# A change to a kernel

A Trainium2 kernel in raw Bass. Each change is traced through the code before it is run; then its result is given, and at the end why.

## The inputs

From the reference program:

~~~python
D_MODEL = 1024
BATCH = 1
SEQ = 256
DEPTH = 2
D_MIX = D_MODEL
W_GROUP = D_MIX // 4
HEAD_DIM = 64
ROT_DIM = HEAD_DIM // 4
ROPE_THETA = 500000.0
Q_BLOCK = 128
EPS = 1e-6
DSA_HEADS = W_GROUP // HEAD_DIM
IDX_HEADS = 8
IDX_DIM = 32
IDX_ROT = IDX_DIM // 4
DSA_TOPK = 256
NSA_HEADS = W_GROUP // HEAD_DIM
CMP_LEN = 32
CMP_STRIDE = 16
SLC_BLOCK = 64
SLC_TOPN = 16
WINDOW = 512
CONV_WIDTH = 3
POOL_GROUPS = 4
POOL_WINDOWS = (2, 4, 8, 16)
POOL_CH = W_GROUP // POOL_GROUPS
D_IN = sum(w for _, w in IN_SPLITS)
take_rows = jax.vmap(lambda a, i: a[i])
GRID_W = 64
CTX_LEN = 256
D_FF = 2816
GLA_HEADS = 4
GLA_DK = 64
GLA_DV = 128
GLA_QK = GLA_HEADS * GLA_DK
GLA_V = GLA_HEADS * GLA_DV
GLA_RANK = 16
GLA_TAU = 16.0
GLA_CHUNK = 64
MLA_HEADS = 4
MLA_D_NOPE = 128
MLA_D_ROPE = 64
MLA_D_V = 128
MLA_D_CQ = 384
MLA_D_CKV = 128
MLA_SCALE = (MLA_D_NOPE + MLA_D_ROPE) ** -0.5
NA_HEADS = 16
NA_HEAD_DIM = 64
NA_KH = 8
NA_KW = 16
ROPE_BASE = 10000.0
N_EVEN = (DEPTH + 1) // 2
def setup_inputs(seed=0):
    out = dict(first_inputs(seed))
    for name, value in second_inputs(seed + 1).items():
        if name != "x":
            out[name + "_2"] = value
    return out
def setup_inputs(seed=0):
    import zlib
    import numpy as np
    out = dict(_drawn_inputs(seed))
    spreads = {}
    factors = {'pe_cmp': 8.0,
     'gla_wg2_b_2': 2.948,
     'gla_norm_g_2': 8.0,
     'mla_q_norm_g_2': 8.0,
     'mla_kv_norm_g_2': 8.0,
     'na_rpb_2': 5.028}
    for name, (base, spread) in spreads.items():
        noise = np.random.default_rng([zlib.crc32(name.encode()), seed]).standard_normal(out[name].shape)
        drawn = base * np.exp(spread * noise) if base else spread * noise
        out[name] = __import__('jax').numpy.asarray(drawn.astype(out[name].dtype))
    for name, factor in factors.items():
        out[name] = (out[name] * factor).astype(out[name].dtype)
    return out
~~~

## The kernel

This version passes the check below. Parts that the changes do not touch are left out, as marked.

~~~python
from contextlib import ExitStack
import numpy as np
import concourse.bass as bass
from concourse import mybir
F32 = mybir.dt.float32
F32R = mybir.dt.float32r
ALU = mybir.AluOpType
ACT = mybir.ActivationFunctionType
AX = mybir.AxisListType.X
P = 128
D = 1024
KT = D // P
T = 256
DEPTH = 2
EPS = 1e-6
HD = 64
DFF = 2816
FH = DFF // P // 2
ALPHA = (2 * DEPTH) ** 0.25
TOPK = T // 4
NCMP = (T - 32) // 16 + 1
GC = 64
MLA_SCALE = 192.0 ** -0.5
# ... lines 24 to 39 left out
    after = {}
    for u in range(-1, 8):
        after[u] = []
# ... lines 43 to 111 left out
C2, C2_N = columns([("ropeM", 2 * T), ("gmask", 2 * P), ("reset", 2 * T)])
# ... lines 113 to 115 left out
class Idx:
# ... lines 117 to 124 left out
    def turn(self):
        return BANKED[self.base] // RING
# ... lines 127 to 137 left out
def build(nc, a):
# ... lines 139 to 144 left out
    with ctx:
# ... lines 146 to 157 left out
        X = fixed("X", [P, KT, 2 * T])
        xh = fixed("xh", [P, KT, 2 * T], F32R)
        xl = fixed("xl", [P, KT, 2 * T], F32R)
# ... lines 161 to 167 left out
        tiny = fixed("tiny", [P, 144])
# ... lines 169 to 171 left out
        ends = {}
        def phase(spec):
            out, o = {}, arena0
            for name, shape, *dt in spec:
                n = (int(np.prod(shape[1:])) * 4 + 31) // 32 * 32
                out[name] = nc.alloc_sbuf_tensor_at(name, shape, dt[0] if dt else F32, offset=o)
                o += n
                ends[name] = o
            assert o <= limit, (spec[0][0], o - limit)
            return out
        def cst(name, tab=None, at=None):
            at, tab = at or CONST, tab or const
            o, n = at[name]
            return tab[:, o:o + n]
        def vcol(name, i, n=1):
            o, _ = VEC[name]
            return vec[:, o + i:o + i + n]
        ident, ones = cst("ident"), cst("ones")
        PS = ctx.enter_context(nc.psum_tensor("PS", [P, 8, 512], F32))
# ... lines 191 to 196 left out
        chunk_used, cond_in, cond_ready = sig("chunk_used"), sig("cond_in"), sig("cond_ready")
# ... lines 198 to 200 left out
        b1 = phase([("CZ", [P, KT, 64]), ("TR", [P, 512]), ("c1", [P, C1_N]), ("MIX", [P, 8, T]), ("SM", [P, 2, 4, T]),
# ... lines 202 to 204 left out
        ff = phase([("HH", [P, FH, 2 * T], F32R), ("HL", [P, FH, 2 * T], F32R), ("SQ", [P, KT, 2 * T]),
                    ("HF", [P, 2, 2 * T]), ("SI", [P, 2, 2 * T]), ("NRM", [P, 4, 2 * T]), ("CBR", [P, 2, D])])
        assert ends["W2"] <= ends["NRM"]
        ev = phase([("c2", [P, C2_N]), ("Q", [P, 2, 2 * T]), ("K", [P, 2, 2 * T]), ("LK", [P, 2, 2 * T]),
# ... lines 209 to 216 stand in the diff
                    ("NV", [P, 4, 1024]), ("NP", [P, 4, 512]), ("NPT", [P, 4, 512])])
        def turns_of(name):
            n = next(r[1] for r in RUNS if r[0] == name)
            turns = (n - (START[name] + n == NSLABS)) // 4
            return turns if turns >= 2 else 0
        def runs_of(eng, name, step):
# ... lines 223 to 242 left out
        def split_hi(act, i, n):
            act.wait_ge(slab_full[i.slot], i.count(16, 16 * (i.turn + 1)))
            if i.base >= FIRST_LEN:
                act.wait_ge(slab_used, i.count(4, i.base - 1))
            act.activation(high(i)[:, 0:n], raw[:, i.slot, 0:n], ACT.Copy).then_inc(hi_done, 1)
        def split_lo(eng, i, n, who="dve"):
            eng.wait_ge(hi_done, i.count(4, HI[i.base] + 1))
            eng.tensor_tensor(low(i)[:, 0:n], raw[:, i.slot, 0:n], high(i)[:, 0:n].bitcast(F32),
                              ALU.subtract).then_inc(lo_done[who], 1)
# ... lines 252 to 270 left out
        def product(pe, out, i, tiles, rows=slice(0, P), ready=None):
            hi, rest_ = high(i), low(i)
# ... lines 273 to 326 left out
            def after(self, ins):
                self.n += 1
                ins.then_inc(self.sem, 1)
                self.eng.wait_ge(self.sem, self.n)
# ... lines 331 to 333 left out
        def inverse_root(ch, dve, out, ins):
            roots["dve"] += 1
            ins.then_inc(on["var_ready"], 1)
            dve.wait_ge(on["root_done"], roots["dve"])
            ch.after(dve.reciprocal(out, out))
        def act_root(act, out):
            roots["act"] += 1
            act.wait_ge(on["var_ready"], roots["act"])
            act.activation(out, out, ACT.Sqrt).then_inc(on["root_done"], 1)
        def bc(ap, n):
            return ap.unsqueeze(1).broadcast_to([ap.shape[0], n, ap.shape[1]])
# ... lines 345 to 353 left out
        ccol = lambda name: cst(name, c1, C1)
        def keys_of(u):
            kind, blk = UNITS[u]
# ... lines 357 to 367 stand in the diff
        ADA = ff["SQ"][:, :, :].rearrange("p (s a) n -> p s (a n)", s=CHUNK_RING)
        CBR = ff["CBR"]
        @block.sync
# ... lines 371 to 410 left out
        c2 = ev["c2"]
        W = ev["W"]
# ... lines 413 to 415 left out
        OA_ = ev["OA"]
        LOGS = (work(G_), OA_[:, 0:2, :])
        SUMS = (work(B_), OA_[:, 2:4, :])
# ... lines 419 to 425 stand in the diff
                s0 = START["eout" if m == 1 else "oout"]
                return [(Idx(s0 + n), slice(2 * n, 2 * n + 2)) for n in range(4)]
            s0 = START["ffo{1}{0}1".format(*FFN_STAGES[m])]
            return [(Idx(s0 + k), slice(k, k + 1)) for k in range(KT)]
        EARLY = {m: 6 if m in (1, 4) else 7 for m in range(6)}
        SQUARES = np.cumsum([0] + [5 if m in (1, 4) else KT for m in range(6)]).tolist()
        def hidden_before(m, half):
            return ([0, 2, 3, 5].index(m) * 2 + half) * FH
# ... lines 434 to 439 left out
        def act_modulate(act, m):
            for k in range(KT):
                act.wait_ge(on["x_chunk"], KT * m + k + 1)
                if k:
                    for cols, scale, shift in modulations(m):
                        mm = act.activation(SQ[:, k, cols], X[:, k, cols], ACT.Identity, bias=shift(k), scale=scale(k))
                    mm.then_inc(on["v_act"], 1)
                    act.wait_ge(on["v_act"], (KT - 1) * m + k)
# ... lines 448 to 453 left out
        def act_scale(act, m):
            act.wait_ge(on["xm_lo"], KT * (m + 1))
            act.activation(X[:, :, 0:WIDTH[m]], X[:, :, 0:WIDTH[m]], ACT.Copy, scale=ALPHA).then_inc(on["x_scaled"], 1)
# ... lines 457 to 550 left out
                dve.tensor_tensor(X[:, k, 0:n], X[:, k, 0:n], PS[:, 4, 0:n], ALU.subtract).then_inc(on["x_centred"], 1)
# ... lines 552 to 556 left out
            dve.tensor_scalar(mu, PS[:, 5, 0:nt], 1.0 / D, None, ALU.mult).then_inc(on["row_ready"], 1)
# ... lines 558 to 561 left out
            dve.tensor_scalar(var, var, 0.0, EPS, ALU.max, ALU.add).then_inc(on["var_ready"], 1)
# ... lines 563 to 638 left out
        def dve_ffn(dve, ch, m):
            l, f, j, n = FFN_STAGES[m]
            for half in range(2):
                h0 = hidden_before(m, half)
                def hidden(i, k):
# ... lines 644 to 657 left out
                    dve.tensor_tensor(hl, hf, hh.bitcast(F32), ALU.subtract).then_inc(on["h_lo"], 1)
# ... lines 659 to 669 left out
                if half and m in CHUNKS_END:
                    dve.wait_ge(chunk_used, CHUNKS_END[m])
                    for g in {0: (1, 2), 2: (3, 4), 3: (5,)}[m]:
                        cols = mod_columns(g)
                        o = VEC["adab"][0] + 24 * g
                        ch.after(dve.tensor_tensor(cols, cols, bl(vec[:, o:o + 24], 2), ALU.add))
# ... lines 676 to 793 stand in the diff
            act_modulate(act, 1)
            s0 = START["even"]
            def act_gate_logs(d):
                act.wait_ge(on["z_in"], d + 1)
                ch.after(act.activation(work(T1), work(T1), ACT.Exp))
                act.activation(work(T1), work(T1), ACT.Ln, bias=1.0).then_inc(on["z_ln"], 1)
            def act_gate_exps(d):
# ... lines 801 to 806 left out
                act.activation(work(QBS[d]), SUMS[d], ACT.Exp).then_inc(on["ge_done"], 1)
                act.activation(work(G_), LOGS[d], ACT.Exp)
                act.activation(tiny[:, o + 32:o + 48], tiny[:, o:o + 16], ACT.Exp).then_inc(on["ge_done"], 1)
# ... lines 810 to 813 left out
            for k in range(9):
# ... lines 815 to 820 left out
                if k == 5:
                    act.wait_ge(drained[1 - i.par], (i.d - 1) // 2 + 1)
                    act.activation(ml["VM"][:, :, :], ev["CQ"][:, :, :], ACT.Square).then_inc(on["cq_sq"], 1)
# ... lines 824 to 834 left out
            act.wait_ge(on["cq_ready"], 1)
            act.activation(CH, ev["CQ"][:, :, :], ACT.Copy).then_inc(on["cq_hi"], 1)
# ... lines 837 to 839 left out
            act.activation(ev["OA"][:, :, :], PS[:, 0:4, :], ACT.Copy).then_inc(on["oa_done"], 1)
            turned_keys(1)
            act.wait_ge(on["oa_done"], 2)
            act.activation(W[:, 0:4, :], ev["OA"][:, :, :], ACT.Square).then_inc(on["gq_sq"], 1)
            for k in range(7):
# ... lines 845 to 854 stand in the diff
            for i, chunks in last_slabs(m):
                dense(pe, i, 2, KT, xh, xl, 0, WIDTH[m], first_done=on["half_out"] if chunks.stop == KT else None)
            pe_sums(pe, m)
        def pe_even(pe):
            s0 = START["even"]
            def gate_inputs(d):
                o, _ = SML["wg2"]
                for ft in range(2):
                    r = slice(32 * d, 32 * d + 16)
                    mm = pe.matmul(PS[:, 4 + ft, :], sml[r, o + ft * P:o + (ft + 1) * P], ev["LK"][r, 0, :], start=True, stop=True)
                mm.then_inc(on["z_out"], 1)
            def turn_keys(d):
                pe.wait_ge(on["kq_ready"], d + 1)
                for ft in range(2):
                    for tt in range(4):
                        mm = pe.transpose(PS[:, 4 + ft, tt * P:(tt + 1) * P], W[:, 2 * G_ + ft, tt * P:(tt + 1) * P], ident)
                mm.then_inc(on["kd_t"], 1)
            for k in range(9):
                i = Idx(s0 + k)
                if k in (5, 6):
                    token_major(pe, i, 4, 256, xh, xl, KT)
                elif k == 0:
                    dense_pair(pe, i, 2 * T, KT)
                elif k > 1:
                    dense(pe, i, 2, KT, xh, xl, 0, 2 * T)
# ... lines 880 to 885 stand in the diff
                    pe.wait_ge(on["cq_sq"], 1)
                    for t in range(4):
                        for c in range(4):
                            at = t + 4 * (c // 3)
                            mm = pe.matmul(PS[:, 6, at:at + 1], ml["VM"][:, c, t * P:(t + 1) * P], ones[:, 0:1],
                                           start=c % 3 == 0, stop=c >= 2)
                    mm.then_inc(on["cq_sum"], 1)
                if k == 6:
                    pe.wait_ge(on["cq_rstd"], 1)
# ... lines 895 to 898 left out
                    mm.then_inc(on["cq_rows"], 1)
# ... lines 900 to 903 left out
            for d in range(2):
# ... lines 905 to 908 left out
                pe.wait_ge(on["qk_ready"], d + 1)
# ... lines 910 to 915 left out
                if d == 0:
                    pe.wait_ge(on["cq_ready"], 1)
                for c in ORDER[d][:7]:
                    cp, tt = c % 2, c // 2
                    rows = slice(cp * HD, cp * HD + HD)
# ... lines 921 to 933 left out
                pe.wait_ge(on["qb_ready"], d + 1)
# ... lines 935 to 942 left out
            pe.wait_ge(on["cq_lo"], 1)
            for k in range(3):
                dense(pe, Idx(START["uq"] + k), 2, 3, CH, CL, 0, 2 * T)
                if k == 0:
                    pe.wait_ge(on["gq_sq"], 1)
# ... lines 948 to 950 left out
                    mm.then_inc(on["gq_sum"], 1)
                if k == 2:
                    pe.wait_ge(on["gq_rstd"], 1)
                    for h in range(4):
                        for t in range(4):
                            o = 104 + 4 * h + t
                            mm = pe.matmul(PS[:, 4 + h, t * P:(t + 1) * P], tiny[:, o:o + 1].broadcast_to([P, P]), ident, start=True, stop=True)
                    mm.then_inc(on["gq_rows"], 1)
            for k in range(4):
                i = Idx(START["ukv"] + k)
                if k < 2:
                    slab_begin(pe, i)
                    for c in range(2):
                        mm = product(pe, PS[:, 2 * i.par + c, :], i, [(c * P, CH[:, 3, :], CL[:, 3, :])])
# ... lines 965 to 980 stand in the diff
            S, OA, CQ = ev["S"], ev["OA"], ev["CQ"]
            chunks = lambda t: t.rearrange("p f (c t) -> p (f c) t", t=GC)
            def gate_input(d):
                dve.wait_ge(on["z_out"], d + 1)
                for ft in range(2):
                    mm = dve.tensor_scalar(LOGS[d][:, ft, :], PS[:, 4 + ft, :], vcol("bg", 2 * d + ft), None, ALU.add)
# ... lines 987 to 992 left out
            def gate_sums(d):
# ... lines 994 to 1011 left out
                dve.tensor_tensor(g, bl(tot, GC), b, ALU.subtract).then_inc(on["ge_in"], 1)
                dve.wait_ge(on["ge_in"], 2 * d + 2)
            def gate_products(d):
                dve.wait_ge(on["ge_done"], 2 * d + 2)
                dve.tensor_tensor(work(G_), work(G_), ev["K"][:, :, :], ALU.mult).then_inc(on["kq_ready"], 1)
                dve.tensor_tensor(work(QE), work(QE), ev["Q"][:, :, :], ALU.mult)
                dve.tensor_tensor(work(KE), work(KE), ev["K"][:, :, :], ALU.mult).then_inc(on["qk_ready"], 1)
                dve.tensor_tensor(work(QBS[d]), work(QBS[d]), ev["Q"][:, :, :], ALU.mult).then_inc(on["qb_ready"], 1)
            for k in range(9):
                i = Idx(s0 + k)
                dve_ahead(dve, i)
                if k < 7:
# ... lines 1024 to 1026 left out
                    elif k in (1, 2):
                        mm = dve.tensor_copy(ev["K" if k == 1 else "LK"][:, :, :], banks(i, 2 * T))
                    elif k in (5, 6):
                        mm = dve.tensor_copy(ev["V"][:, :, 256 * (k - 5):256 * (k - 4)],
                                             banks(i, 512).rearrange("p a (b n) -> p (a b) n", b=2))
                    else:
                        mm = dve.tensor_copy(CQ[:, 2 * (k - 3):2 * (k - 3) + 2, :], banks(i, 2 * T))
                    mm.then_inc(drained[i.par], 1)
                if k == 3:
                    gate_input(0)
# ... lines 1037 to 1042 stand in the diff
                    dve.tensor_scalar(tiny[:, 108:112], PS[:, 6, 4:8], 1.0 / P, EPS, ALU.mult, ALU.add).then_inc(on["var_ready"], 1)
                    roots["dve"] += 1
                    gate_products(0)
                    dve.wait_ge(on["root_done"], roots["dve"])
                    dve.reciprocal(tiny[:, 104:112], tiny[:, 104:112]).then_inc(on["cq_rstd"], 1)
                if k == 6:
                    gate_input(1)
                if k == 7:
                    dve.wait_ge(on["cq_rows"], 1)
# ... lines 1052 to 1055 left out
                    mm.then_inc(on["cq_ready"], 1)
                    gate_sums(1)
            for d in range(2):
# ... lines 1059 to 1064 left out
                for n, c in enumerate(ORDER[d][:7]):
                    cp, tt = c % 2, c // 2
# ... lines 1067 to 1079 left out
                if d == 0:
                    gate_products(1)
                    dve.wait_ge(on["cq_hi"], 1)
                    dve.tensor_tensor(CL, CQ[:, :, :], CH.bitcast(F32), ALU.subtract).then_inc(on["cq_lo"], 1)
            dve.wait_ge(on["og_out"], 2)
            dve.tensor_tensor(OA[:, :, :], OA[:, :, :], PS[:, 0:4, :], ALU.add).then_inc(on["oa_done"], 1)
            dve.wait_ge(on["oa_done"], 2)
            QN, VM = ml["QN"], ml["VM"]
            for k in range(7):
# ... lines 1089 to 1094 left out
                    mm = dve.tensor_copy(ml["QR"][:, :, :], banks(i, 2 * T))
                elif k < 5:
                    mm = dve.tensor_copy(ml["KN"][:, 2 * (k - 3):2 * (k - 3) + 2, :], banks(i, 2 * T))
                else:
                    mm = dve.tensor_copy(VM[:, :, 256 * (k - 5):256 * (k - 4)],
                                         banks(i, 512).rearrange("p a (b n) -> p (a b) n", b=2))
                mm.then_inc(drained[i.par], 1)
                if k == 0:
                    dve.wait_ge(on["gq_sum"], 1)
                    dve.tensor_scalar(tiny[:, 104:120], PS[:, 4, 0:16], 1.0 / P, EPS, ALU.mult, ALU.add).then_inc(on["var_ready"], 1)
                    roots["dve"] += 1
                if k == 1:
                    dve.wait_ge(on["root_done"], roots["dve"])
# ... lines 1108 to 1131 stand in the diff
                act_ahead(act, i)
                act_squares(act, m, i, chunks)
            act_end(act, m)
        def dve_out(dve, ch, m, l, name):
            dve.wait_ge(on["x_scaled"], m + 1)
            for k in range(4):
                i = Idx(START[name] + k)
                dve_ahead(dve, i)
                for c in range(2):
                    if k == 3 and c == 0:
                        dve.wait_ge(on["half_out"], 1 if m == 1 else 2)
# ... lines 1143 to 1145 left out
                    if k == 3 and c == 0:
                        mm.then_inc(on["x6_ready"], 1)
# ... lines 1148 to 1150 left out
        def pe_pairs(pe):
            def scores(w):
                hp, blk = w // 2, w % 2
                if w >= 2:
                    pe.wait_ge(on["n_exp"], 2 * w - 2)
                for e in range(2):
                    r = slice(e * HD, e * HD + HD)
                    pe.matmul(PS[:, 2 * (w % 2) + e, :], od["NQ"][r, hp, blk * P:(blk + 1) * P], od["NK"][r, hp, :],
                              start=True, stop=True).then_inc(on["n_max"], 1)
            def turn(w):
                for e in range(2):
                    pe.wait_ge(on["n_norm"], 2 * w + e + 1)
                    if w:
                        pe.wait_ge(on["n_copy"], 2 * w + e - 1)
                    for kt in range(4):
                        mm = pe.transpose(PS[:, 4 + e, kt * P:(kt + 1) * P], od["NP"][:, 2 * (w % 2) + e, kt * P:(kt + 1) * P], ident)
                    mm.then_inc(on["n_tr"], 1)
            def output(w):
                hp, blk = w // 2, w % 2
                pe.wait_ge(on["n_copy"], 2 * w + 2)
                if hp >= 2 and blk == 0:
                    pe.wait_ge(on["n_lo"], hp - 1)
                for kt in range(4):
                    for e in range(2):
                        mm = pe.matmul(PS[e * HD:e * HD + HD, 6 + hp % 2, blk * P:(blk + 1) * P],
                                       od["NV"][:, kt, (2 * hp + e) * HD:(2 * hp + e + 1) * HD],
                                       od["NPT"][:, 2 * (w % 2) + e, kt * P:(kt + 1) * P], start=kt == 0, stop=kt == 3)
                mm.then_inc(on["n_pv"], 1)
# ... lines 1179 to 1187 left out
        def act_pairs(act):
            def exp(v):
                act.wait_ge(on["n_soft"], v + 1)
                if v >= 4:
                    act.wait_ge(on["n_tr"], v - 3)
                act.activation(od["NP"][:, v % 4, :], PS[:, v % 4, :], ACT.Exp, bias=tiny[:, v % 4:v % 4 + 1],
                               accum_out=tiny[:, 4 + v % 4:5 + v % 4]).then_inc(on["n_exp"], 1)
            def copy(v):
                act.wait_ge(on["n_tr"], v + 1)
                if v >= 4:
                    act.wait_ge(on["n_pv"], v // 2 - 1)
                act.activation(od["NPT"][:, v % 4, :], PS[:, 4 + v % 2, :], ACT.Copy).then_inc(on["n_copy"], 1)
            def hi(hp):
                act.wait_ge(on["n_pv"], 2 * hp + 2)
                act.activation(xh[:, hp, 0:T], PS[:, 6 + hp % 2, 0:T], ACT.Copy).then_inc(on["n_hi"], 1)
# ... lines 1203 to 1214 left out
        def dve_pairs(dve, ch):
            def maxima(v):
                w, e = v // 2, v % 2
                h, blk = 2 * (w // 2) + e, w % 2
                dve.wait_ge(on["n_max"], v + 1)
                o = PS[:, v % 4, 0:T].rearrange("p (r c) -> p r c", c=64)
                ch.after(dve.tensor_tensor(o, o, od["RPB"][:, h, 3 - 2 * blk:7 - 2 * blk, :], ALU.add))
                dve.tensor_reduce(tiny[:, v % 4:v % 4 + 1], PS[:, v % 4, :], AX, ALU.max, negate=True).then_inc(on["n_soft"], 1)
            def normal(v):
                dve.wait_ge(on["n_exp"], v + 1)
                r = tiny[:, 8 + v % 4:9 + v % 4]
                ch.after(dve.reciprocal(r, tiny[:, 4 + v % 4:5 + v % 4]))
                p = od["NP"][:, v % 4, :]
                dve.tensor_scalar(p, p, r, None, ALU.mult).then_inc(on["n_norm"], 1)
            def lo(hp):
                dve.wait_ge(on["n_hi"], hp + 1)
                dve.tensor_tensor(xl[:, hp, 0:T], PS[:, 6 + hp % 2, 0:T], xh[:, hp, 0:T].bitcast(F32), ALU.subtract)\
                    .then_inc(on["n_lo"], 1)
# ... lines 1233 to 1296 left out
        def _(pool):
# ... lines 1298 to 1307 left out
            for l in range(DEPTH):
# ... lines 1309 to 1330 left out
                lo, hi = slice(0, HD), slice(HD, P)
# ... lines 1332 to 1340 left out
                pool.tensor_tensor(W2[:, :, 16:], pm[:, :, :], DU[:, :, 16:], ALU.subtract).then_inc(on["pool_in"], 1)
# ... lines 1342 to 1347 left out
        def _(act):
# ... lines 1349 to 1354 left out
            def softmax_exp(l, u):
                n = keys_of(u)
                act.wait_ge(on["soft_max"], l * UN + u + 1)
                for g in range(4):
                    m = act.activation(b1["SM"][:, u % 2, g, 0:n], b1["SM"][:, u % 2, g, 0:n], ACT.Exp,
                                       bias=tiny[:, 8 * (u % 2) + g:8 * (u % 2) + g + 1],
                                       accum_out=tiny[:, 16 + 8 * (u % 2) + g:17 + 8 * (u % 2) + g])
                m.then_inc(on["exp_done"], 1)
            def block1(l):
# ... lines 1364 to 1438 left out
                for k in range(4):
                    i = Idx(s0 + PLAN.index(("out", k)))
                    act_ahead(act, i)
                    if l == DEPTH - 1 and k < 3:
# ... lines 1443 to 1445 left out
                        for c in CTX_PARTS[k]:
                            m = act.activation(xh[:, c, T:2 * T], X[:, c, T:2 * T], ACT.Identity, bias=mod[:, 0, 0, c, 1:2],
                                               scale=mod[:, 0, 1, c, 1:2])
# ... lines 1449 to 1477 left out
        def _(pe):
# ... lines 1479 to 1487 left out
            def scores(l, u):
                kind, blk = UNITS[u]
                if u >= 2:
                    pe.wait_ge(on["soft_max"], l * UN + u - 1)
                q = {"A": 0}.get(kind, 3)
                for g in range(4):
                    h = (g % 2) * 2 + g // 2
                    r = slice((h % 2) * HD, (h % 2) * HD + HD)
                    lhs = b1["QK"][r, q + h // 2, blk * P:(blk + 1) * P]
                    if kind == "C":
                        rhs = b1["KC"][r, 0, 0:NCMP]
                    else:
                        rhs = b1["QK"][r, {"A": 2, "S": 5, "W": 6}[kind], 0:keys_of(u)]
                    o = (h // 2) * T
                    m = pe.matmul(PS[:, 2 + (u % 2) * 2 + h % 2, o:o + keys_of(u)], lhs, rhs, start=True, stop=True)
                m.then_inc(on["scores_out"], 1)
# ... lines 1504 to 1613 left out
        def _(dve):
# ... lines 1615 to 1619 left out
            def soft1(l, u):
# ... lines 1621 to 1623 left out
                if kind == "A":
                    bias = b1["AB"][:, 0:P] if blk == 0 else b1["AB"][:, P:]
                elif kind == "C":
                    bias = ccol("cmpm")[:, 16 * blk:16 * blk + NCMP]
                else:
                    bias = ccol("tri")[:, P:2 * P] if blk == 0 else ccol("tri")
# ... lines 1630 to 1634 left out
                nm = tiny[:, 8 * (u % 2):8 * (u % 2) + 4]
                ch.after(dve.tensor_reduce(nm, s, AX, ALU.max, negate=True))
                dve.tensor_scalar(nm, nm, FLOOR, None, ALU.min).then_inc(on["soft_max"], 1)
# ... lines 1638 to 1648 left out
                dve.tensor_tensor(s, s, bl(r, n), ALU.mult).then_inc(on["p_ready"], 1)
# ... lines 1650 to 1684 left out
            def rope(l, j):
                t, nch, tab = ((b1["QI"], 3, "ropeI"), (b1["QK"], 7, "ropeA"))[j]
                dve.wait_ge(on["perms_done"], 3 * l + j + 1)
                cs = ccol(tab)
# ... lines 1689 to 1695 left out
            def rope_compressed(l):
                dve.wait_ge(on["perms_done"], 3 * l + 3)
                cs = ccol("ropeC")
# ... lines 1699 to 1705 left out
            def block1(l):
# ... lines 1707 to 1840 left out
                for k in range(4):
                    i = Idx(s0 + PLAN.index(("out", k)))
                    dve_ahead(dve, i)
                    if l == DEPTH - 1 and k < 3:
                        part = CTX_PARTS[k]
                        both = slice(part[0], part[-1] + 1)
# ... lines 1847 to 1864 left out
            dve_modulate(dve, 0, lambda k: dve.scalar_tensor_tensor(out=X[:, k, 0:T], in0=X[:, k, 0:T], scalar=vcol("fnorm", k),
                                                                    in1=tiny3[:, :], op0=ALU.mult, op1=ALU.mult))
# ... lines 1867 to 1885 left out
def rope_tables(pos_angles, head, rot, interleaved=False):
# ... lines 1887 to 1889 left out
    for p in range(P):
# ... lines 1891 to 1895 left out
        else:
            half = rot // 2
# ... lines 1898 to 1900 left out
def constants():
# ... lines 1902 to 1922 left out
    c2 = np.concatenate([cm, sm, same & (q[:, None] <= q[None, :]), same & (q[:, None] > q[None, :]), reset], 1)
# ... lines 1924 to 1929 left out
def pack(x, norm_w, w_in, w_out, conv_w, pe_cmp, w_cmp_k, w_cmp_v, pool_w, pool_scale, final_norm_w,
# ... lines 1931 to 1958 left out
    for l in range(DEPTH):
        for f, wi, wo in ((1, ffn1_w_in_2[l], ffn1_w_out_2[l]), (2, ffn2_w_in_2[l], ffn2_w_out_2[l])):
            for half in range(2):
                ms = range(half * FH, half * FH + FH)
                out[f"ffi{f}{l}{half}"] = np.stack([slab(wi, chunk(cols, m), chunk(cols, m) + DFF) for m in ms])
                rows = wo[half * FH * P:(half + 1) * FH * P]
# ... lines 1965 to 2013 left out
~~~

## The check

Each version is built for the chip and then run in the instruction-level simulator with its race detector on. The run must end, and the outputs must be finite and agree with the reference within bounds. A version can fail by a data race, a semaphore race, a deadlock, NaN or inf, wrong values, a read of memory that it has not written, or a refusal by the build. The simulator fills memory that was never written with NaN and refuses most reads of bytes that still belong to an earlier tile.

## Change 1, to the kernel above

~~~diff
--- before.py
+++ after.py
@@ -209,8 +209,8 @@
                     ("V", [P, 4, 512]), ("CQ", [P, 4, 2 * T]), ("RS", [P, 4, 2 * T]),
                     ("W", [P, 12, 2 * T]), ("KDT", [P, 2, 4, P]), ("S", [P, 8, 2, P]),
                     ("OA", [P, 4, 2 * T])])
-        ml = phase([("c2_", [P, C2_N]), ("PR", [P, 2, 512]), ("K_", [P, 2, 2 * T]), ("LK_", [P, 2, 2 * T]),
-                    ("PTM", [P, 2, 512]), ("V_", [P, 2, 512]), ("CQ_", [P, 4, 2 * T]),
+        ml = phase([("c2_", [P, C2_N]), ("PR", [P, 4, 512]), ("LK_", [P, 2, 2 * T]),
+                    ("PTM", [P, 4, 512]), ("CQ_", [P, 4, 2 * T]),
                     ("RS_", [P, 4, 2 * T]), ("SQ_", [P, 4, 2 * T]), ("QN", [P, 4, 2 * T]),
                     ("QR", [P, 2, 2 * T]), ("KN", [P, 4, 2 * T]), ("VM", [P, 4, 512])])
         od = phase([("nmask", [P, 64]), ("RPB", [P, 16, 7, 64]), ("NQ", [P, 8, T]), ("NK", [P, 8, 2 * T]),
@@ -357,11 +357,10 @@
             return NCMP if kind == "C" else P * (blk + 1)
         names = """xl_written mix_rest x_chunk v_done cz_zero tr_ready mod_cols late_in ctx_in kc_raw conv_done
                     sq_ready rms_in rms_out xm_written perms_done roped blk_ready idx_scores_out idx_relu idx_used scores_out
-                    soft_max exp_done p_ready pt_ready pt_copied pv_done o_taken pool_in pool_out var_ready root_done mixh_done x6_ready half_out x_centred row_ready row_out ln_all ln_sixth v_act cq_rstd cq_rows gq_rstd gq_rows qk_ready qb_ready n_max n_soft n_exp n_norm n_tr n_copy n_pv n_hi n_lo ctx_hi ctx_lo
+                    soft_max exp_done p_ready pt_ready pt_copied pv_done o_taken pool_in pool_out var_ready root_done mixh_done x6_ready half_out x_centred row_ready row_out ln_all ln_sixth v_act cq_rstd cq_rows gq_rstd gq_rows qk_ready qb_ready rk_out gq_read m_max m_soft m_exp m_norm m_tr m_copy m_pv m_hi m_lo n_max n_soft n_exp n_norm n_tr n_copy n_pv n_hi n_lo ctx_hi ctx_lo
                     mixl_done gates_e kc_ready rms_sum sc_ready mod_final xm_hi xm_lo x_scaled gate_act h_hi h_lo ln_sq ln_in
                     ln_sum z_out z_in z_ln ge_in ge_done kq_ready kd_t kdt_done att_out att_masked u_out s_ready og_out oa_done
-                    gq_sum gq_sq mg_hi mg_ready cq_sq cq_sum cq_ready cq_hi cq_lo qk2_ready rm_out c2_in c3_in fmax fsoft fexp
-                    fnorm ftr fcopy fpv fhi flo qkv_ready""".split()
+                    gq_sum gq_sq mg_hi mg_lo mg_ready cq_sq cq_sum cq_ready cq_hi cq_lo qk2_ready rm_out c2_in c3_in qkv_ready""".split()
         on = {n: sig(n) for n in names}
         block = ctx.enter_context(nc.Block())
         STAGE_OF = {base: m for m, steps in CHUNK_STEPS.items() for base, _ in steps}
@@ -419,7 +418,7 @@
         TINY = (0, 48)
         CH, CL = xh[:, 4:8, :], xl[:, 4:8, :]
         ORDER = ([4, 5, 6, 7, 0, 1, 2, 3], [7, 6, 5, 4, 3, 2, 1, 0])
-        MLA_UNITS = [(h, blk, 0) for h in range(4) for blk in range(2)] + [(h, blk, 1) for h in range(4) for blk in range(2)]
+        MLA_PAIRS = [(hp, blk, c) for c in range(2) for hp in range(2) for blk in range(2)]
         NA_PAIRS = 16
         def last_slabs(m):
             if m in (1, 4):
@@ -676,118 +675,123 @@
                         mod_scales(dve, g)
                 steps_of(f"ffo{f}{l}{half}", down)
             post_norm(dve, ch, m)
-        def unit_keys(units, u):
-            return (0, 2 * T) if units[u][2] == 0 else (T, 2 * T)
-        def groups(units, na):
-            step = 4 if na else 2
-            return {g * step + step - 1: g for g in range(len(units) // step)}
-        def pe_attend(pe, units, na, f0, g0, q_ap, k_ap, v_ap, pr, ptm):
-            def score(u):
-                h, blk, ctx_ = units[u]
-                k0, k1 = unit_keys(units, u)
-                if f0 + u >= 2 and u >= 2:
-                    pe.wait_ge(on["fexp"], f0 + u - 1)
-                pairs = q_ap(h, ctx_ * T + blk * P, k0, k1)
-                for n, (q, k) in enumerate(pairs):
-                    mm = pe.matmul(PS[:, u % 2, 0:k1 - k0], q, k, start=n == 0, stop=n == len(pairs) - 1)
-                mm.then_inc(on["fmax"], 1)
-            score(0)
-            score(1)
-            def turn(u):
-                k0, k1 = unit_keys(units, u)
-                pe.wait_ge(on["fnorm"], f0 + u + 1)
-                if u >= 2:
-                    pe.wait_ge(on["fcopy"], f0 + u - 1)
-                for kt in range((k1 - k0) // P):
-                    mm = pe.transpose(PS[:, 2 + u % 2, kt * P:(kt + 1) * P], pr[:, u % 2, kt * P:(kt + 1) * P], ident)
-                mm.then_inc(on["ftr"], 1)
-            def output(u):
-                h, blk, ctx_ = units[u]
-                k0, k1 = unit_keys(units, u)
-                pe.wait_ge(on["fcopy"], f0 + u + 1)
-                g = u // (4 if na else 2)
-                if g >= 2 and u % (4 if na else 2) == 0:
-                    pe.wait_ge(on["flo"], g0 + g - 1)
-                rows = slice((h % 2) * HD, (h % 2) * HD + HD) if na else slice(0, P)
+        def mla_keys(w):
+            return MLA_PAIRS[w][2] * T, 2 * T
+        def pe_mla(pe):
+            def scores(w):
+                hp, blk, c = MLA_PAIRS[w]
+                k0, k1 = mla_keys(w)
+                q = slice(c * T + blk * P, c * T + (blk + 1) * P)
+                if w >= 2:
+                    pe.wait_ge(on["m_exp"], 2 * w - 2)
+                for e in range(2):
+                    pe.matmul(PS[:, 2 * (w % 2) + e, 0:k1 - k0], ml["QN"][:, 2 * hp + e, q], ml["KN"][:, 2 * hp + e, k0:k1], start=True, stop=False)
+                for e in range(2):
+                    r = slice(e * HD, e * HD + HD)
+                    pe.matmul(PS[:, 2 * (w % 2) + e, 0:k1 - k0], ml["QR"][r, hp, q], ev["LK"][r, 1, k0:k1], start=False, stop=True)\
+                        .then_inc(on["m_max"], 1)
+            def turn(w):
+                k0, k1 = mla_keys(w)
+                for e in range(2):
+                    pe.wait_ge(on["m_norm"], 2 * w + e + 1)
+                    if w:
+                        pe.wait_ge(on["m_copy"], 2 * w + e - 1)
+                    for kt in range((k1 - k0) // P):
+                        mm = pe.transpose(PS[:, 4 + e, kt * P:(kt + 1) * P], ml["PR"][:, 2 * (w % 2) + e, kt * P:(kt + 1) * P], ident)
+                    mm.then_inc(on["m_tr"], 1)
+            def output(w):
+                hp, blk, c = MLA_PAIRS[w]
+                k0, k1 = mla_keys(w)
+                g = w // 2
+                pe.wait_ge(on["m_copy"], 2 * w + 2)
+                if g >= 2 and blk == 0:
+                    pe.wait_ge(on["m_lo"], g - 1)
                 nk = (k1 - k0) // P
-                for kt in range(nk):
-                    mm = pe.matmul(PS[rows, 4 + g % 2, blk * P:(blk + 1) * P], v_ap(h, k0 // P + kt),
-                                   ptm[:, u % 2, kt * P:(kt + 1) * P], start=kt == 0, stop=kt == nk - 1)
-                mm.then_inc(on["fpv"], 1)
-            for u in range(len(units)):
-                turn(u)
-                if u + 2 < len(units):
-                    score(u + 2)
-                if u:
-                    output(u - 1)
-            output(len(units) - 1)
-        def act_attend(act, units, na, f0, g0, scale, pr, ptm, chunk0):
-            ends = groups(units, na)
-            def exp(u):
-                k0, k1 = unit_keys(units, u)
-                act.wait_ge(on["fsoft"], f0 + u + 1)
-                if u >= 2:
-                    act.wait_ge(on["ftr"], f0 + u - 1)
-                act.activation(pr[:, u % 2, 0:k1 - k0], PS[:, u % 2, 0:k1 - k0], ACT.Exp, scale=scale,
-                               bias=tiny[:, u % 2:u % 2 + 1], accum_out=tiny[:, 2 + u % 2:3 + u % 2]).then_inc(on["fexp"], 1)
+                for e in range(2):
+                    for kt in range(nk):
+                        mm = pe.matmul(PS[:, 6 + g % 2, e * T + blk * P:e * T + (blk + 1) * P],
+                                       ml["VM"][:, k0 // P + kt, (2 * hp + e) * P:(2 * hp + e + 1) * P],
+                                       ml["PTM"][:, 2 * (w % 2) + e, kt * P:(kt + 1) * P], start=kt == 0, stop=kt == nk - 1)
+                mm.then_inc(on["m_pv"], 1)
+            scores(0)
+            scores(1)
+            for w in range(len(MLA_PAIRS)):
+                turn(w)
+                if w + 2 < len(MLA_PAIRS):
+                    scores(w + 2)
+                if w:
+                    output(w - 1)
+            output(len(MLA_PAIRS) - 1)
+        def act_mla(act):
+            n = len(MLA_PAIRS)
+            def exp(v):
+                k0, k1 = mla_keys(v // 2)
+                act.wait_ge(on["m_soft"], v + 1)
+                if v >= 4:
+                    act.wait_ge(on["m_tr"], v - 3)
+                act.activation(ml["PR"][:, v % 4, 0:k1 - k0], PS[:, v % 4, 0:k1 - k0], ACT.Exp, scale=MLA_SCALE,
+                               bias=tiny[:, v % 4:v % 4 + 1], accum_out=tiny[:, 4 + v % 4:5 + v % 4]).then_inc(on["m_exp"], 1)
+            def copy(v):
+                k0, k1 = mla_keys(v // 2)
+                act.wait_ge(on["m_tr"], v + 1)
+                if v >= 4:
+                    act.wait_ge(on["m_pv"], v // 2 - 1)
+                act.activation(ml["PTM"][:, v % 4, 0:k1 - k0], PS[:, 4 + v % 2, 0:k1 - k0], ACT.Copy).then_inc(on["m_copy"], 1)
             def hi(g):
-                size = 4 if na else 2
-                act.wait_ge(on["fpv"], f0 + (g + 1) * size)
-                ctx_ = units[g * size][2]
-                act.activation(xh[:, chunk0 + g % (8 if na else 4), ctx_ * T:ctx_ * T + T], PS[:, 4 + g % 2, 0:T], ACT.Copy)\
-                    .then_inc(on["fhi"], 1)
+                hp, blk, c = MLA_PAIRS[2 * g]
+                act.wait_ge(on["m_pv"], 2 * g + 2)
+                act.activation(xh[:, 4 + 2 * hp:6 + 2 * hp, c * T:(c + 1) * T], PS[:, 6 + g % 2, :].rearrange("p (e t) -> p e t", e=2),
+                               ACT.Copy).then_inc(on["m_hi"], 1)
             exp(0)
-            for u in range(len(units)):
-                if u + 1 < len(units):
-                    exp(u + 1)
-                k0, k1 = unit_keys(units, u)
-                act.wait_ge(on["ftr"], f0 + u + 1)
-                if u >= 2:
-                    act.wait_ge(on["fpv"], f0 + u - 1)
-                act.activation(ptm[:, u % 2, 0:k1 - k0], PS[:, 2 + u % 2, 0:k1 - k0], ACT.Copy).then_inc(on["fcopy"], 1)
-                if u - 1 in ends:
-                    hi(ends[u - 1])
-            hi(ends[len(units) - 1])
-        def dve_attend(dve, ch, units, na, f0, g0, scale, pr, chunk0):
-            ends = groups(units, na)
-            def maxima(u):
-                h, blk, ctx_ = units[u]
-                k0, k1 = unit_keys(units, u)
-                dve.wait_ge(on["fmax"], f0 + u + 1)
-                s = PS[:, u % 2, 0:k1 - k0]
-                if na:
-                    for half in range(2):
-                        r, rows = 2 * blk + half, slice(half * HD, half * HD + HD)
-                        o = PS[rows, u % 2, 0:T].rearrange("p (r c) -> p r c", c=64)
-                        mm = dve.tensor_tensor(o, o, od["RPB"][rows, h, 3 - r:7 - r, :], ALU.add)
-                    ch.after(mm)
-                nm = tiny[:, u % 2:u % 2 + 1]
-                mm = dve.tensor_reduce(nm, s, AX, ALU.max, negate=True)
-                if scale != 1.0:
-                    ch.after(mm)
-                    mm = dve.tensor_scalar(nm, nm, scale, None, ALU.mult)
-                mm.then_inc(on["fsoft"], 1)
+            exp(1)
+            for w in range(n):
+                for e in range(2):
+                    if w + 1 < n:
+                        exp(2 * w + 2 + e)
+                    copy(2 * w + e)
+                if 2 <= w < 6:
+                    act.wait_ge(on["mg_ready"], w - 1)
+                    act.activation(xh[:, w - 2, :], ev["OA"][:, w - 2, :], ACT.Copy).then_inc(on["mg_hi"], 1)
+                if w and w % 2 == 0:
+                    hi(w // 2 - 1)
+            hi(n // 2 - 1)
+        def dve_mla(dve, ch):
+            n = len(MLA_PAIRS)
+            def maxima(v):
+                k0, k1 = mla_keys(v // 2)
+                dve.wait_ge(on["m_max"], v + 1)
+                nm = tiny[:, v % 4:v % 4 + 1]
+                ch.after(dve.tensor_reduce(nm, PS[:, v % 4, 0:k1 - k0], AX, ALU.max, negate=True))
+                dve.tensor_scalar(nm, nm, MLA_SCALE, None, ALU.mult).then_inc(on["m_soft"], 1)
+            def normal(v):
+                k0, k1 = mla_keys(v // 2)
+                dve.wait_ge(on["m_exp"], v + 1)
+                r = tiny[:, 8 + v % 4:9 + v % 4]
+                ch.after(dve.reciprocal(r, tiny[:, 4 + v % 4:5 + v % 4]))
+                q = ml["PR"][:, v % 4, 0:k1 - k0]
+                dve.tensor_scalar(q, q, r, None, ALU.mult).then_inc(on["m_norm"], 1)
             def lo(g):
-                size = 4 if na else 2
-                dve.wait_ge(on["fhi"], g0 + g + 1)
-                ctx_ = units[g * size][2]
-                c = chunk0 + g % (8 if na else 4)
-                dve.tensor_tensor(xl[:, c, ctx_ * T:ctx_ * T + T], PS[:, 4 + g % 2, 0:T],
-                                  xh[:, c, ctx_ * T:ctx_ * T + T].bitcast(F32), ALU.subtract).then_inc(on["flo"], 1)
+                hp, blk, c = MLA_PAIRS[2 * g]
+                dve.wait_ge(on["m_hi"], g + 1)
+                both, q = slice(4 + 2 * hp, 6 + 2 * hp), slice(c * T, (c + 1) * T)
+                dve.tensor_tensor(xl[:, both, q], PS[:, 6 + g % 2, :].rearrange("p (e t) -> p e t", e=2), xh[:, both, q].bitcast(F32),
+                                  ALU.subtract).then_inc(on["m_lo"], 1)
             maxima(0)
-            for u in range(len(units)):
-                k0, k1 = unit_keys(units, u)
-                dve.wait_ge(on["fexp"], f0 + u + 1)
-                r = tiny[:, 4 + u % 2:5 + u % 2]
-                mm = dve.reciprocal(r, tiny[:, 2 + u % 2:3 + u % 2])
-                ch.after(mm)
-                p = pr[:, u % 2, 0:k1 - k0]
-                dve.tensor_scalar(p, p, r, None, ALU.mult).then_inc(on["fnorm"], 1)
-                if u + 1 < len(units):
-                    maxima(u + 1)
-                if u - 2 in ends:
-                    lo(ends[u - 2])
-            lo(ends[len(units) - 1])
+            maxima(1)
+            for w in range(n):
+                for e in range(2):
+                    normal(2 * w + e)
+                    if w + 1 < n:
+                        maxima(2 * w + 2 + e)
+                if w < 4:
+                    dve.tensor_tensor(ev["OA"][:, w, :], ev["OA"][:, w, :], ev["RS"][:, w, :], ALU.mult).then_inc(on["mg_ready"], 1)
+                else:
+                    dve.wait_ge(on["mg_hi"], w - 3)
+                    dve.tensor_tensor(xl[:, w - 4, :], ev["OA"][:, w - 4, :], xh[:, w - 4, :].bitcast(F32), ALU.subtract)\
+                        .then_inc(on["mg_lo"], 1)
+                if w >= 3 and w % 2:
+                    lo((w - 3) // 2)
+            lo(n // 2 - 1)
         def act_even(act, ch):
             act.wait_ge(on["x_chunk"], KT + 1)
             act.dma_start(c2[:, :], a["c2"]).then_inc(on["c2_in"], 16)
@@ -845,10 +849,7 @@
                 act_ahead(act, Idx(START["uq"] + k))
                 if k == 1:
                     act_root(act, tiny[:, 104:120])
-                if k == 5:
-                    act.wait_ge(on["mg_ready"], 1)
-                    act.activation(xh[:, 0:4, :], ev["OA"][:, :, :], ACT.Copy).then_inc(on["mg_hi"], 1)
-            act_attend(act, MLA_UNITS, False, 0, 0, MLA_SCALE, ml["PR"], ml["PTM"], 4)
+            act_mla(act)
             act.dma_start(CBR[:, :, :], a["cond"].rearrange("p (b n) -> p b n", b=2)).then_inc(cond_in, 16)
             act_out(act, 1)
         def pe_out(pe, m):
@@ -880,6 +881,7 @@
                 if k == 3:
                     pe.wait_ge(drained[1 - i.par], (i.d - 1) // 2 + 1)
                     gate_inputs(0)
+                    pe.matmul(PS[:, 7, 0:T], cst("permM"), ev["LK"][:, 1, 0:T], start=True, stop=True).then_inc(on["rk_out"], 1)
                 if k == 5:
                     pe.wait_ge(on["z_in"], 1)
                     gate_inputs(1)
@@ -965,16 +967,14 @@
                     mm.then_inc(slab_used, 1)
                 else:
                     token_major(pe, i, 4, 256, CH, CL, 1, krow=3)
+                if k == 1:
+                    pe.wait_ge(on["gq_read"], 1)
+                    pe.matmul(PS[:, 4, :], cst("permM"), ml["QR"][:, :, 0:T], start=True, stop=True).then_inc(on["rm_out"], 1)
             last_pair(pe, Idx(START["ukv"] + 3))
-            pe.wait_ge(on["mg_ready"], 1)
-            pe.matmul(PS[:, 4, :], cst("permM"), ml["QR"][:, :, 0:T], start=True, stop=True)
-            pe.matmul(PS[:, 5, 0:T], cst("permM"), ev["LK"][:, 1, 0:T], start=True, stop=True).then_inc(on["rm_out"], 1)
             pe.wait_ge(on["qk2_ready"], 1)
-            def qk(h, q0, k0, k1):
-                r = slice((h % 2) * HD, (h % 2) * HD + HD)
-                return [(ml["QN"][:, h, q0:q0 + P], ml["KN"][:, h, k0:k1]), (ml["QR"][r, h // 2, q0:q0 + P], ev["LK"][r, 1, k0:k1])]
-            pe_attend(pe, MLA_UNITS, False, 0, 0, qk, None, lambda h, tt: ml["VM"][:, tt, h * P:(h + 1) * P], ml["PR"], ml["PTM"])
-            pe.wait_ge(on["flo"], 8)
+            pe_mla(pe)
+            pe.wait_ge(on["m_lo"], 4)
+            pe.wait_ge(on["mg_lo"], 4)
             pe_out(pe, 1)
         def dve_even(dve, ch):
             s0 = START["even"]
@@ -1037,6 +1037,12 @@
                 if k == 4:
                     dve.wait_ge(on["c2_in"], 16)
                     gate_sums(0)
+                    dve.wait_ge(on["rk_out"], 1)
+                    rk = OA_[:, 0, 0:T]
+                    dve.tensor_tensor(rk, PS[:, 7, 0:T], cst("ropeM", c2, C2)[:, T:2 * T], ALU.mult)
+                    lk = ev["LK"][:, 1, 0:T]
+                    ch.after(dve.tensor_tensor(lk, lk, cst("ropeM", c2, C2)[:, 0:T], ALU.mult))
+                    ch.after(dve.tensor_tensor(lk, lk, rk, ALU.add))
                 if k == 5:
                     dve.wait_ge(on["cq_sum"], 1)
                     ch.after(dve.tensor_scalar(tiny[:, 104:108], PS[:, 6, 0:4], 1.0 / 384, EPS, ALU.mult, ALU.add))
@@ -1108,24 +1114,17 @@
                     dve.reciprocal(tiny[:, 104:120], tiny[:, 104:120]).then_inc(on["gq_rstd"], 1)
                 if k == 3:
                     dve.wait_ge(on["gq_rows"], 1)
-                    ch.after(dve.scalar_tensor_tensor(out=OA[:, :, :], in0=OA[:, :, :], scalar=vcol("gnorm", 0), in1=PS[:, 4:8, :],
-                                                      op0=ALU.mult, op1=ALU.mult))
-                if k == 4:
-                    dve.tensor_tensor(OA[:, :, :], OA[:, :, :], ev["RS"][:, :, :], ALU.mult).then_inc(on["mg_ready"], 1)
-            dve.wait_ge(on["mg_hi"], 1)
-            ch.after(dve.tensor_tensor(xl[:, 0:4, :], OA[:, :, :], xh[:, 0:4, :].bitcast(F32), ALU.subtract))
-            dve.wait_ge(on["rm_out"], 1)
-            cs = cst("ropeM", c2, C2)
-            CT, ST = cs[:, 0:T], cs[:, T:2 * T]
-            LK, PR, QR = ev["LK"], ml["PR"], ml["QR"]
-            rq, rk = PR[:, 0, :].rearrange("p (c t) -> p c t", c=2), PR[:, 1, 0:T]
-            dve.tensor_tensor(rq, PS[:, 4, :].rearrange("p (c t) -> p c t", c=2), bc(ST, 2), ALU.mult)
-            dve.tensor_tensor(rk, PS[:, 5, 0:T], ST, ALU.mult)
-            dve.tensor_tensor(QR[:, :, 0:T], QR[:, :, 0:T], bc(CT, 2), ALU.mult)
-            ch.after(dve.tensor_tensor(LK[:, 1, 0:T], LK[:, 1, 0:T], CT, ALU.mult))
-            dve.tensor_tensor(QR[:, :, 0:T], QR[:, :, 0:T], rq, ALU.add)
-            dve.tensor_tensor(LK[:, 1, 0:T], LK[:, 1, 0:T], rk, ALU.add).then_inc(on["qk2_ready"], 1)
-            dve_attend(dve, ch, MLA_UNITS, False, 0, 0, MLA_SCALE, ml["PR"], 4)
+                    dve.scalar_tensor_tensor(out=OA[:, :, :], in0=OA[:, :, :], scalar=vcol("gnorm", 0), in1=PS[:, 4:8, :],
+                                             op0=ALU.mult, op1=ALU.mult).then_inc(on["gq_read"], 1)
+                if k == 5:
+                    dve.wait_ge(on["rm_out"], 1)
+                    cs, QR = cst("ropeM", c2, C2), ml["QR"]
+                    rq = ml["PR"][:, 0, :].rearrange("p (c t) -> p c t", c=2)
+                    dve.tensor_tensor(rq, PS[:, 4, :].rearrange("p (c t) -> p c t", c=2), bc(cs[:, T:2 * T], 2), ALU.mult)
+                    ch.after(dve.tensor_tensor(QR[:, :, 0:T], QR[:, :, 0:T], bc(cs[:, 0:T], 2), ALU.mult))
+                    dve.tensor_tensor(QR[:, :, 0:T], QR[:, :, 0:T], rq, ALU.add).then_inc(on["qk2_ready"], 1)
+            dve.wait_ge(on["gq_read"], 1)
+            dve_mla(dve, ch)
             dve_out(dve, ch, 1, 0, "eout")
         def act_out(act, m):
             for i, chunks in last_slabs(m):
~~~

### Trace

1. Hunks in order:
- `ml`: PR and PTM go from [P,2,512] to [P,4,512]; `K_` and `V_` go.
- Names: `f*` removed; `rk_out`, `gq_read`, `m_*`, `mg_lo` added.
- `MLA_UNITS` becomes `MLA_PAIRS`, 8 pairs (hp, blk, c).
- New `pe_mla`/`act_mla`/`dve_mla`: scores in banks 0-3, transposes 4-5, outputs 6-7; tiny columns 0-11. They interleave the OA gating (`mg_ready`, `mg_hi`, `mg_lo`).
- `act_even`: the one-shot `mg_hi` goes, `act_mla` is called; the `cond` DMA into CBR still follows.
- `pe_even`: rotated key product into bank 7 at k==3; QR product into bank 4 at ukv k==1; final waits become `m_lo` 4 and `mg_lo` 4.
- `dve_even`: LK rotation at k==4 with scratch `OA_[:, 0, 0:T]`; `gq_read` at k==3, QR rotation at k==5, OA gating moved into `dve_mla`.

2. Layout in bytes from arena0. ev: c2 holds 512+256+512 = 1280 columns, 5120 B; Q to 9216, K to 13312, LK to 17408, V to 25600, CQ to 33792, RS to 41984, W to 66560, KDT to 70656, S to 78848, OA to 87040. New ml: PR 5120-13312 (Q and K), LK_ unchanged, PTM 17408-25600 (V), then CQ_, RS_, SQ_, QN at W 4:8, QR at W 8:10, KN over W 10:12 and KDT, VM on S. All later tiles keep their places, so the size does not grow. For step 8, ff: HH 22528, HL 45056, SQ 61440, HF 65536, SI 69632, NRM 77824, CBR 77824-86016.

3. Early key rotation. Does PE read LK before its drain? `pe.wait_ge(drained[1 - i.par], ...)` stands before `gate_inputs(0)` and the new matmul, covering slab k=2. Does DVE overwrite LK while PE reads it? `dve.wait_ge(on["rk_out"], 1)` orders that; `gate_inputs(1)` reads only `LK[r, 0, :]`. Scratch `OA_[:, 0, 0:T]` belongs to LOGS[1], first written by `gate_input(1)` at k==6 on the same engine. OA overlaps CBR too, but `dve.wait_ge(chunk_used, CHUNKS_END[m])` in the preceding FFN covers its users at this point. c2 is loaded under `c2_in` 16. The read of `rk` comes after a `ch.after` on a later instruction; VectorE is strict FIFO. What last touched bank 7 lies partly in left-out lines.

4. QR product. PE waits `gq_read` 1 at ukv k==1; DVE raises it in its k==3 (ukv 0), after QR's drain at k==2 and after reading PS 4:8. PE's ukv 0 comes before that wait, so there is no circle. DVE at k==5 (ukv 2) waits `rm_out`, sent before PE's ukv 2 slab. This closes.

5. Does `qk2_ready` now come too early? It is raised at DVE k==5, while the k==6 drain still reads banks of the last slab into VM, and `scores(0)`, `scores(1)` write banks 0-3. Whether `last_pair(pe, ...)` waits for that drain is in left-out lines. Left unresolved.

6. Pair pipeline, by hand.
- `scores(2)` waits `m_exp` 2: exps 0 and 1 have left banks 0,1. `scores(7)` waits 12, exps through 11.
- `exp(v)`, v>=4, waits `m_tr` v-3, so PR slot v%4 has been transposed. `copy(v)` waits `m_pv` v//2-1; v=4 needs 1, pair 0's output has read PTM 0,1.
- `turn(w)` waits `m_copy` 2w+e-1, freeing bank 4+e. `output(4)` waits `m_lo` 1, `output(6)` waits 2: banks 6 and 7 have been read by ACT and DVE.
- tiny: maxima(v+4) follows normal(v) on DVE, which waited exp v; the slots hold.
- Each accumulation group of `scores(w)` has its own bank: it opens two groups in two banks, each closed by its QR matmul. In `output`, the e=0 group ends before e=1 starts, so clearing written bits costs nothing finished.
- Operands: 512 columns at most, fp32 SBUF; ACT writes xh from a 3-D PSUM view [P,2,256]. Legal.

7. Deadlock? DVE does mg products at w=0..3 unconditionally. ACT at w=2..5 waits `mg_ready` 1..4, satisfied by DVE's earlier pairs. DVE at w=4 waits `mg_hi` 1, sent by ACT at w=2 after copies 4,5, which need norms 5,6 from DVE w=2. At w=7 DVE waits `mg_hi` 4, sent by ACT at w=5 after copies through 11, which need norm 12 from DVE w=5. ACT's hi(0) at w=2 needs `output(1)`, which follows `turn(2)` and `scores(4)` (`m_exp` 6, done at ACT w=1). No cycle. Final `m_lo` is 4 and `mg_lo` is 4, matching.

8. The old code finished every OA read before attention; now the read sits in `dve_mla`: `dve.tensor_tensor(xl[:, w - 4, :], ev["OA"][:, w - 4, :], ...)` for w=4..7. After `act_mla(act)` ACT issues `act.dma_start(CBR[:, :, :], a["cond"]...)`. Does that write touch OA? OA[:, 3, :] is 78848+6144 = 84992 to 87040; CBR ends at 86016. So 1024 bytes per partition, OA[:, 3, 0:256], are shared.

Is the read ordered before the DMA? The w=7 order on DVE is normal(14), normal(15), then `wait mg_hi 4` and the OA[:, 3] read, then lo(2), then lo(3). ACT's last wait before the DMA is in hi(3): `m_pv` 8. That is `output(7)`, which waits `m_copy` 16, from copy(15), which waits `m_tr` 16, from `turn(7)`, which waits `m_norm` 16: normal(15). The chain ends at normal(15), issued before the OA[:, 3] read. Other links back from DVE: `output(6)` waits `m_lo` 2, which is lo(1) at w=5, also earlier; lo(2) and lo(3) are waited on only by PE, after its loop (`m_lo` 4, `mg_lo` 4), and ACT does not wait on those before the DMA. The DMA line itself carries no wait, and its destination is written by the SDMA engines, not held behind anything on VectorE after normal(15).

For comparison, OA[:, 2] (82944-84992) is read at w=6, before normal(14), so the chain covers it. OA[:, 0] and OA[:, 1] likewise. VM's shared tail (77824-78848) is read by `output`, covered by `m_pv` 8. Only the w=7 read is loose.

9. In time the read usually comes first, since turn, copy, output and hi follow normal(15) before the DMA. The Trainium skill's architecture page says engines run in parallel and synchronize only through semaphores, so no ordering exists here; the race is in the program whatever the timing. If step 5's unseen line also lacks a wait, that would be a bank race, the same class.

10. Weighing: arithmetic, operands and waits of the pair pipeline hold, and no deadlock appears. The access that decides is the CBR load against DVE's last OA read, an unordered write and read of 1024 bytes per partition, which a race detector is expected to report. The forecast is a data race in SBUF.

Verdict before the run: it fails with a data race (chance of passing: 7 in 100).

### Result

The version failed with a data race.

~~~text
RaceCondition: Single-core race (core 0)
WRITE(CBR_93) without proper synchronization with prior op READ(OA_104) which is DVE instruction #975, but this WRITE is only synchronized with DVE instructions through #974. The current op is SDMA packets on HWDGE queue of Activation (qActDynamicHW) engines 0,1,2,3,4,5,6,7,8,9,10,11,12,13,14,15 (#8 on engine 0).
Prior Instruction I-16192 : DVE TensorTensor wait:S[mg_hi]>=4 out=[dt.float32r@xl_54_set+1536:[[4096, 128], [1, 512]]] in=[dt.float32@OA_104_set+1536:[[2048, 128], [1, 512]], dt.float32@xh_53_set+1536:[[4096, 128], [1, 512]]] op=AluOpType.subtract  update:S[mg_lo]++1
Current Instruction I-2110 : ACT DMACopy out=[dt.float32@CBR_93_set:[[2048, 128], [1, 2048]]] in=[dt.float32@cond_dram_set:[[2048, 128], [1, 2048]]] queue=qActDynamicHW mode=Copy oob_is_err=True cce_op=AluOpType.bypass single_packet=False ant_dge_precooked=True  update:S[cond_in]+=16
~~~

## Trying a fix

Step 8 found it: `WRITE(CBR_93)` is the `cond` load, and DVE instruction #975 is the w=7 read of OA at +1536; the load is ordered only through #974. A repair can make ACT wait for `mg_lo` 4 before that DMA.

~~~diff
--- before.py
+++ after.py
@@ -851,4 +851,5 @@
                     act_root(act, tiny[:, 104:120])
             act_mla(act)
+            act.wait_ge(on["mg_lo"], 4)
             act.dma_start(CBR[:, :, :], a["cond"].rearrange("p (b n) -> p b n", b=2)).then_inc(cond_in, 16)
             act_out(act, 1)
~~~

`mg_lo` rises exactly four times, the last on completion of the OA[:, 3] read, so the load now follows it. That read needs `mg_hi` 4, which ACT sends at w=5, before the new wait, so no circle forms. VM's shared tail stays covered by `m_pv` 8. The remaining risk is a second fault hidden by the first, such as the drain question of step 5 or a later user of CBR; the rest of the pipeline traced clean. Chance of passing: 88 in 100.

The patched version passed the check.

The pass confirms that ordering the `cond` load behind `mg_lo` 4 removes the reported race and lets the run end with agreeing outputs; the patched version was not run on a chip. The wait cures the fault, since the increment belongs to the read itself. It keeps the whole change. It gives up only the freedom of the load, and of ACT's later work, to start before that read ends.

## Why change 1 failed

The deciding rule, from the Trainium skill's architecture page, is that engines synchronize only through semaphores, so a load into shared bytes whose last reader is another engine needs a wait that reaches that read. Before the change the whole `xl[:, 0:4, :]` subtraction stood before `dve_attend`, so every norm that ACT depended on followed it. Nothing on a chip orders that load behind the read either; neither version was run on one.

The trace in hindsight. The forecast was right. Step 8 decided it: the overlap of 1024 bytes recounts, OA[:, 3] is the only loose row, and the chain ends at normal(15), as the message bears out. Step 5, on `last_pair` and the early `qk2_ready`, and step 3, on what last touched bank 7, rested on left-out lines. The patched version keeps all of those lines and adds only the `mg_lo` wait, so the check has no objection to either; that settles nothing about the chip.

To carry over. When a read is moved into a later software-pipelined loop, check each later write, a DMA's included, into memory that overlaps it: follow the waits of the engine that issues the write back and see whether one of them reaches that read or all stop short of it.
